# A change to a kernel

A Trainium2 kernel in Tile. Each change is traced through the code before it is run; then its result is given, and at the end why.

## The inputs

From the reference program:

~~~python
D_MODEL = 1024
BATCH = 1
SEQ = 512
DEPTH = 1
D_FF = 2816
RMS_EPS = 1e-6
N_DIR = 2
D_HYENA = 512
HYENA_ORDER = 2
HYENA_BANDS = 16
HYENA_EMB = 2 * HYENA_BANDS + 1
HYENA_FFN = 64
HYENA_MIN_DECAY = abs(math.log(1e-2)) / 1.5
HYENA_MAX_DECAY = abs(math.log(1e-2)) / 0.3
FILTER_EPS = 1e-6
D_RWKV = 512
RWKV_HEAD = 64
RWKV_HEADS = D_RWKV // RWKV_HEAD
DECAY_LORA = 64
AAA_LORA = 64
GATE_LORA = 160
GN_EPS = 64e-5
N_HY_IN = 3 * D_HYENA
N_RW_IN = 3 * D_RWKV + N_DIR * (DECAY_LORA + AAA_LORA) + GATE_LORA
N_GATE = 2 * D_MODEL
N_IN = N_HY_IN + N_RW_IN + N_GATE
DEPTH_2 = 2
N_A = DEPTH_2 // 2
N_B = DEPTH_2 - N_A
A_HEADS = 8
A_QK_DIM = D_MODEL // 2 // A_HEADS
A_V_DIM = D_MODEL // A_HEADS
A_QK_W = A_HEADS * A_QK_DIM
A_V_W = A_HEADS * A_V_DIM
A_IN_WIDTH = 2 * A_QK_W + A_V_W + 2 * A_HEADS + A_V_W
A_CHUNK = 128
B_HEADS = 8
B_Q_LORA = 384
B_KV_LORA = 256
B_NOPE = 128
B_ROPE = 64
B_V = 128
B_QBLOCK = 128
ROPE_THETA = 10000.0
D_FF_2 = 4 * D_MODEL
EPS = 1e-6
def setup_inputs(seed=0):
    out = dict(first_inputs(seed))
    for name, value in second_inputs(seed + 1).items():
        if name != "x":
            out[name + "_2"] = value
    return out
def setup_inputs(seed=0):
    import zlib
    import numpy as np
    out = dict(_drawn_inputs(seed))
    spreads = {}
    factors = {'rw_w2': 3.657,
     'rw_k_k': 5.124,
     'rw_k_a': 3.487,
     'rw_ln_w': 4.85,
     'rw_ln_b': 8.0,
     'ffn2_norm': 3.066,
     'norm_g_2': 3.071,
     'a_head_g_2': 8.0,
     'kv_ada_b_2': 3.66,
     'kv_norm_g_2': 8.0,
     'kv_latent_g_2': 8.0,
     'b_q_latent_g_2': 8.0}
    for name, (base, spread) in spreads.items():
        noise = np.random.default_rng([zlib.crc32(name.encode()), seed]).standard_normal(out[name].shape)
        drawn = base * np.exp(spread * noise) if base else spread * noise
        out[name] = __import__('jax').numpy.asarray(drawn.astype(out[name].dtype))
    for name, factor in factors.items():
        out[name] = (out[name] * factor).astype(out[name].dtype)
    return out
~~~

## The kernel

This version passes the check below. Parts that the changes do not touch are left out, as marked.

~~~python
import itertools
import math
from contextlib import ExitStack
import numpy as np
import concourse.bacc as bacc
import concourse.bass as bass
import concourse.tile as tile
from concourse import mybir
from concourse.bass_utils import run_bass_kernel_spmd
F32 = mybir.dt.float32
F32R = mybir.dt.float32r
I32 = mybir.dt.int32
AF = mybir.ActivationFunctionType
ALU = mybir.AluOpType
AX = mybir.AxisListType
PSUM = bass.MemoryType.PSUM
DRAM = bass.MemoryType.DRAM
EXP_HALF = math.exp(-0.5)
TWO_PI = 2.0 * math.pi
EVEN_ODD = np.concatenate([np.arange(0, 512, 2), np.arange(1, 512, 2)])
HALVES = (slice(0, 256), slice(256, 512))
_VECS = [
# ... lines 23 to 27 left out
_COL = {}
# ... lines 29 to 32 left out
N_COLS = _n
_CST = [
# ... lines 35 to 37 left out
_CS = {}
# ... lines 39 to 42 left out
N_CST = _n
N_EARLY = _CS["inv"]
def _columns(v):
    v = np.asarray(v).reshape(-1)
    pad = -len(v) % 128
    if pad:
        v = np.concatenate([v, np.zeros(pad, v.dtype)])
    return v.reshape(-1, 128).T
def _pad_cols(w, n):
    return np.concatenate([w, np.zeros(w.shape[:-1] + (n - w.shape[-1],), w.dtype)], axis=-1)
def _blocks(w):
    k, m = w.shape
    return np.ascontiguousarray(w.reshape(k // 128, 128, m // 128, 128).transpose(2, 1, 0, 3))
def _flat(w):
    b = _blocks(w)
    return np.ascontiguousarray(b.transpose(1, 0, 2, 3).reshape(128, -1, 128))
def _wide(w):
    k, m = w.shape
    return np.ascontiguousarray(w.reshape(k // 256, 2, 128, m // 512, 512).transpose(3, 0, 2, 1, 4))
def _constants():
    c = np.zeros((128, N_CST), np.float64)
    def put(name, v):
        v = np.asarray(v)
        c[: v.shape[0], _CS[name]: _CS[name] + v.shape[1]] = v
    i = np.arange(128)
    put("ident", np.eye(128))
    put("blk", (i[:, None] // 64 == i[None] // 64))
    same = i[:, None] // 64 == i[None] // 64
    put("tri", np.concatenate([
        same & (i[:, None] <= i[None]), same & (i[:, None] >= i[None])], 1))
    s, t = i[:, None] % 64, np.arange(64)[None]
    sign = np.where(i[:, None] < 64, -1.0, 1.0)
    put("mab", np.concatenate([sign * (s < t), sign * (s > t)], 1))
    put("mrb", np.concatenate([s <= t, s >= t], 1))
    put("i64", s == t)
    put("negt", -(EVEN_ODD / 511.0).reshape(4, 128).T)
    put("inv", np.tile((10000.0 ** (-np.arange(32) / 32.0))[:, None], (4, 1)))
    put("sgn", np.where(i // 32 % 2 == 0, -1.0, 1.0)[:, None])
    put("cmask", i[:, None] <= i[None])
    put("cneg", np.where(i[None] <= i[:, None], 0.0, -1e30))
    f, n = np.arange(256)[None], EVEN_ODD[:, None]
    half = TWO_PI * (f + 0.5) * (n + 0.5) / 1024.0
# ... lines 85 to 94 left out
def _arrays(p):
# ... lines 96 to 134 left out
    a["b_out"] = _blocks(f["b_w_out_2"][0])
    a["mlp1"] = np.stack([_blocks(w) for w in f["mlp_w1_2"]])
    a["mlp2"] = np.stack([_blocks(w) for w in f["mlp_w2_2"]])
    a["ada"] = np.concatenate([
# ... lines 139 to 151 left out
class _Pool:
    def __init__(s, K, name, side):
        s.K = K
        s.cm = K.tc.tile_pool(name=name, bufs=1, side=side, reuse_waits="tile")
        s.pool = s.cm.__enter__()
    def t(s, tag, bufs=1, dt=F32, shape=(128, 512)):
        s.K.n += 1
        return s.pool.tile(list(shape), dt, name=f"{tag}{s.K.n}", tag=tag, bufs=bufs)
    def pair(s, tag, bufs=1):
        t = s.t(tag, bufs, F32R, (128, 2, 512))
        return t[:, 0, :], t[:, 1, :]
    def load(s, tag, bufs, src, rows=128):
        t = s.t(tag, bufs)
        s.K.nc.sync.dma_start(t[0:rows, :], src)
        return t
    def close(s):
        s.cm.__exit__(None, None, None)
def _run(steps):
    for _ in steps:
        pass
def _step(side, n):
    for _ in range(n):
        next(side, None)
class _Kernel:
    NRAW, NW, NHOLD, NMM, NSM = 3, 3, 5, 4, 4
    def __init__(s, tc, nc, a, ctx):
        s.tc, s.nc, s.a, s.n = tc, nc, a, 0
        s.cp = ctx.enter_context(tc.tile_pool(name="const", bufs=1))
        s.pp = ctx.enter_context(tc.tile_pool(name="ps", bufs=1, space=PSUM))
        s.dp = ctx.enter_context(tc.tile_pool(name="dr", bufs=1, space=DRAM))
# ... lines 182 to 190 left out
    def mm(s):
        s.n += 1
        return s.pp.tile([128, 512], F32, name=f"mm{s.n}", tag="mm", bufs=s.NMM)
    def sm(s):
        s.n += 1
        return s.pp.tile([128, 512], F32, name=f"sm{s.n}", tag="sm", bufs=s.NSM)
    def const(s, shape, dt=F32):
        s.n += 1
        return s.cp.tile(list(shape), dt, name=f"c{s.n}")
    def dram(s, shape, dt=F32):
        s.n += 1
        return s.dp.tile(list(shape), dt, name=f"d{s.n}")
    def pool(s, name, side="left"):
        return _Pool(s, name, side)
    def col(s, name, k=0):
        o = _COL[name] + k
        return s.cols[:, o:o + 1]
    def cs(s, name, lo=0, hi=None):
        w, o, c = dict(_CST)[name], _CS[name], s.cst
        if o >= N_EARLY:
            o, c = o - N_EARLY, s.cst2
        return c[:, o + lo:o + (w if hi is None else hi)]
    def late(s, X):
        s.cst2 = X.t("cst2", shape=(128, N_CST - N_EARLY))
        s.nc.scalar.dma_start(s.cst2[:, :], s.a["cst"][:, N_EARLY:])
    def wload(s, ap, hold=False):
        nc = s.nc
        k = ap.shape[1]
        raw = s.wp.t("wr", s.NRAW, F32, (128, 8, 128))
        hi, lo = [(s.hp if hold else s.wp).t(n, s.NHOLD if hold else s.NW, F32R, (128, 8, 128)) for n in ("wh", "wl")]
        nc.sync.dma_start(raw[:, 0:k, :], ap)
        nc.scalar.copy(hi[:, 0:k, :], raw[:, 0:k, :])
        nc.vector.tensor_tensor(lo[:, 0:k, :], raw[:, 0:k, :], hi[:, 0:k, :].bitcast(F32), ALU.subtract)
        return hi, lo
    def split(s, src, pair, scale=None):
        nc = s.nc
        hi, lo = pair
        if scale is None:
            nc.scalar.copy(hi, src)
            nc.vector.tensor_tensor(lo, src, hi.bitcast(F32), ALU.subtract)
        else:
            nc.scalar.activation(hi, src, AF.Copy, scale=scale)
            nc.vector.scalar_tensor_tensor(lo, src, scale, hi.bitcast(F32), ALU.mult, ALU.subtract)
        return pair
    def mac(s, ps, w, x, start, stop):
        nc = s.nc
        (whi, wlo), (xhi, xlo) = w, x
        nc.tensor.matmul(ps, whi, xhi, start=start, stop=False)
        nc.tensor.matmul(ps, whi, xlo, start=False, stop=False)
        nc.tensor.matmul(ps, wlo, xhi, start=False, stop=stop)
    def linear(s, ps, ap, xs):
        n = ap.shape[1]
        parts = -(-n // 8)
        step = -(-n // parts)
        ws = [s.wload(ap[:, i:min(i + step, n)]) for i in range(0, n, step)]
        for k in range(n):
            hi, lo = ws[k // step]
            s.mac(ps, (hi[:, k % step, :], lo[:, k % step, :]), xs[k], k == 0, k == n - 1)
    def columns(s, blocks, xs, put):
        for m, ap in enumerate(blocks):
            ps = s.mm()
            s.linear(ps[:, :], ap, xs)
            put(m, slice(0, 512), ps[:, :])
    def weights(s):
        s.n += 1
        s.gp = s.pool(f"xg{s.n}", "right")
        s.xg, s.rg = [s.gp.pair("xg", 8) for _ in range(8)], s.gp.t("rg")
        s.wp = s.pool(f"w{s.n}", "right")
    def unweights(s):
        s.wp.close()
        s.gp.close()
    def hold(s, side="right"):
        s.n += 1
        s.hp = s.pool(f"hold{s.n}", side)
    def unhold(s):
        s.hp.close()
    def project(s, blocks, xs, put, then):
        ws = []
        for ts in HALVES:
            for m, ap in enumerate(blocks):
                if len(ws) == m:
                    ws.append(s.wload(ap, m < s.NHOLD))
                ps, (hi, lo) = s.mm(), ws[m]
                for k in range(len(xs)):
                    s.mac(ps[:, ts], (hi[:, k, :], lo[:, k, :]), [z[:, ts] for z in xs[k]], k == 0, k == len(xs) - 1)
                put(m, ts, ps[:, ts])
            then(ts)
    def lead(s, blocks, xs, hold=True, between=None):
        ws = [s.wload(ap, hold) for ap in blocks]
        ps = [s.mm() if hold and i < s.NMM else s.sm() for i in range(len(blocks))]
        for ts in HALVES:
            for k in range(len(xs)):
                for (hi, lo), p in zip(ws, ps):
                    s.mac(p[:, ts], (hi[:, k, :], lo[:, k, :]), [z[:, ts] for z in xs[k]], k == 0, k == len(xs) - 1)
            if between and ts == HALVES[0]:
                between()
        return ps
    def flat(s, ap):
        n, w = ap.shape[1], None
        for i in range(n):
            if i % 8 == 0:
                w = s.wload(ap[:, i:min(i + 8, n)])
            yield w[0][:, i % 8, :], w[1][:, i % 8, :]
    def wide(s, ap, xs):
        nc = s.nc
        kc = ap.shape[1]
        for n in range(ap.shape[0]):
            ps = [s.mm() for _ in range(4)]
            for i in range(kc):
                whi, wlo = [w.rearrange("p a b -> p (a b)").rearrange("p (k m) -> p k m", k=2) for w in s.wload(
                    ap[n, i].rearrange("p k (a b) -> p (k a) b", a=4))]
                for j in range(2):
                    k = 2 * i + j
                    for t in range(4):
                        ts = slice(128 * t, 128 * t + 128)
                        s.mac(ps[t][:, :], (xs[k][0][:, ts], xs[k][1][:, ts]), (whi[:, j, :], wlo[:, j, :]),
                              k == 0, k == 2 * kc - 1)
            for t in range(4):
                yield n, t, ps[t]
    def rstd(s, P, acc, n, eps=0, ones=None, tag="rs"):
        nc = s.nc
        ps = s.sm()
        nc.tensor.matmul(ps[:, :], s.ones[:, :] if ones is None else ones, acc[:, :], start=True, stop=True)
        r = P.t(tag)
        nc.scalar.activation(r[:, :], ps[:, :], AF.Sqrt, scale=1.0 / n, bias=s.eps[:, eps:eps + 1])
        nc.vector.reciprocal(r[:, :], r[:, :])
        return r
    def sumsq(s, P, acc, src, tag="sq"):
        nc = s.nc
        sq = P.t(tag, 2)
        nc.scalar.activation(sq[:, :], src, AF.Square)
        if acc is not None:
            nc.gpsimd.tensor_tensor(sq[:, :], acc[:, :], sq[:, :], ALU.add)
        return sq
    def squares(s, P, xs, ts, n, out):
        nc, acc = s.nc, [None, None]
        for k, x in enumerate(xs):
            q, eng = k % 2, (nc.vector, nc.gpsimd)[k % 2]
            sq = P.t("sa" if acc[q] is None else "sq", 4, shape=(128, 256))
# ... lines 330 to 335 left out
        ps = s.sm()
        acc = [t for t in acc if t is not None]
        for i, t in enumerate(acc):
            nc.tensor.matmul(ps[:, 0:256], s.ones[:, :], t[:, :], start=i == 0, stop=i == len(acc) - 1)
        nc.scalar.activation(out, ps[:, 0:256], AF.Sqrt, scale=1.0 / n, bias=s.eps[:, 0:1])
        nc.vector.reciprocal(out, out)
    def prep(s, P, x, gname):
        def half(ts):
            for k in range(8):
                s.split(x[k][:, ts], [z[:, ts] for z in s.xg[k]], s.col(gname, k))
            _run(s.squares(P, x, ts, 1024, s.rg[:, ts]))
        return half
    def normed(s, P, x, gname):
        nc, rs = s.nc, s.rg
        def half(ts):
            _run(s.squares(P, x, ts, 1024, rs[:, ts]))
            for k in range(8):
                t = P.t("g2", 3, shape=(128, 256))
                nc.vector.scalar_tensor_tensor(t[:, :], x[k][:, ts], s.col(gname, k), rs[:, ts], ALU.mult, ALU.mult)
                s.split(t[:, :], [z[:, ts] for z in s.xg[k]])
        return half
    def shifted(s, P, x, rs, mods, ts):
        nc = s.nc
        for k in range(8):
            t = P.t("g2", 3, shape=(128, 256))
            sc, sh = mods[0][:, k:k + 1], mods[1][:, k:k + 1]
            hi, lo = [z[:, ts] for z in s.xg[k]]
            nc.vector.scalar_tensor_tensor(t[:, :], x[k][:, ts], sc, rs[:, ts], ALU.mult, ALU.mult)
            nc.scalar.activation(hi, t[:, :], AF.Identity, bias=sh)
            nc.vector.scalar_tensor_tensor(lo, t[:, :], sh, hi.bitcast(F32), ALU.add, ALU.subtract)
    def modulated(s, P, x, mods):
        rs = P.t("rs", 2)
        def half(ts):
            _run(s.squares(P, x, ts, 1024, rs[:, ts]))
            s.shifted(P, x, rs, mods, ts)
        return rs, half
    def residual(s, P, x, y, gcol, ts):
        nc = s.nc
        rs = P.t("rs", 2)
        _run(s.squares(P, y, ts, 1024, rs[:, ts]))
        for k in range(8):
            t = P.t("g2", 3, shape=(128, 256))
            nc.vector.scalar_tensor_tensor(t[:, :], y[k][:, ts], gcol[:, k:k + 1], rs[:, ts], ALU.mult, ALU.mult)
            (nc.vector, nc.gpsimd)[k % 3 == 0].tensor_tensor(x[k][:, ts], x[k][:, ts], t[:, :], ALU.add)
    def mlp(s, X, x, l, gcol, follow, beside=None):
        nc, a = s.nc, s.a
        hs = s.xg
        first = s.lead([a["mlp1"][l, f] for f in range(5)], hs)
        s.unhold()
        P = s.pool(f"mlp{l}")
        y = [P.t("y", 8) for _ in range(8)]
        side = iter(beside() if beside else ())
        for q in range(4):
            h = []
            for f in range(8 * q, 8 * q + 8):
                if f < len(first):
                    ps = first[f]
                else:
                    ps = s.sm() if f == len(first) else s.mm()
                    s.linear(ps[:, :], a["mlp1"][l, f], hs)
                t = P.t("r", 3)
                nc.scalar.activation(t[:, :], ps[:, :], AF.Relu)
                nc.gpsimd.tensor_tensor(t[:, :], t[:, :], t[:, :], ALU.mult)
                h.append(s.split(t[:, :], P.pair("h", 8)))
                _step(side, 2 if f > 7 else 0)
            def put(m, ts, ps):
                if q == 0:
                    nc.scalar.copy(y[m][:, ts], ps)
                else:
                    nc.vector.tensor_tensor(y[m][:, ts], y[m][:, ts], ps, ALU.add)
                _step(side, 2)
            w = [a["mlp2"][l, m, :, 8 * q:8 * q + 8] for m in range(8)]
            if q < 3:
                s.columns(w, h, put)
            else:
                for _ in side:
                    pass
                s.hold()
                out, after = follow()
                def then(ts):
                    s.residual(X, x, y, gcol, ts)
                    after(ts)
                s.project(w, h, put, then)
        P.close()
        return out
    def ffn(s, X, x, wgu, wdn, follow, beside=None, rate=2, first=None, groups=(8, 7, 7)):
        nc, xg, rs = s.nc, s.xg, s.rg
        f0, first = 0, first or s.lead([wgu[f, j] for f in range(2) for j in range(2)], xg)
        s.unhold()
        P = s.pool("ffn")
        side = iter(beside() if beside else ())
        for n in groups:
            h = []
            for f in range(f0, f0 + n):
                if 2 * f < len(first):
                    pg, pu = first[2 * f:2 * f + 2]
                else:
                    pg, pu = [s.sm() if 2 * f == len(first) else s.mm() for _ in range(2)]
                    s.linear(pg[:, :], wgu[f, 0], xg)
                    s.linear(pu[:, :], wgu[f, 1], xg)
                t1, t2 = P.t("g", 2), P.t("up", 2)
                nc.vector.tensor_tensor(t1[:, :], pg[:, :], rs[:, :], ALU.mult)
                nc.scalar.activation(t1[:, :], t1[:, :], AF.Silu)
                nc.vector.tensor_tensor(t2[:, :], pu[:, :], rs[:, :], ALU.mult)
                nc.gpsimd.tensor_tensor(t1[:, :], t1[:, :], t2[:, :], ALU.mult)
                h.append(s.split(t1[:, :], P.pair("h", max(groups))))
                _step(side, rate if f > 5 else 0)
            def put(m, ts, ps):
                nc.vector.scalar_tensor_tensor(x[m][:, ts], ps, 0.5, x[m][:, ts], ALU.mult, ALU.add)
                _step(side, rate)
            w = [wdn[m, :, f0:f0 + n] for m in range(8)]
            f0 += n
            if f0 < 22:
                s.columns(w, h, put)
            else:
                for _ in side:
                    pass
                s.hold()
                out, after = follow()
                s.project(w, h, put, after)
        P.close()
        return out
def _reduce(K, ang, n):
    nc = K.nc
    big = 12582912.0
    nc.vector.tensor_scalar(n, ang, 1.0 / TWO_PI, big, ALU.mult, ALU.add)
    nc.vector.tensor_scalar(n, n, big, None, ALU.subtract)
    c1 = 6.28125
    c2 = float((np.array([TWO_PI - c1], np.float32).view(np.uint32) & np.uint32(0xFFFFF000)).view(np.float32)[0])
    c3 = float(np.float32(TWO_PI - c1 - c2))
    for c in (c1, c2, c3):
        nc.vector.scalar_tensor_tensor(ang, n, -c, ang, ALU.mult, ALU.add)
def _sin(K, ang):
    lim = 3.1415925
    K.nc.vector.tensor_scalar(ang, ang, lim, -lim, ALU.min, ALU.max)
    K.nc.scalar.activation(ang, ang, AF.Sin)
def _dft(K, P, j, shape, width=1536):
    raw = P.t("kt", shape=(128, width))[:, 0:1024]
    K.nc.sync.dma_start(raw, K.a["dft"][j])
    pair = [P.t(f"dft{j}", 2, F32R, (128, 1024)) for _ in range(2)]
    K.split(raw, [t[:, :] for t in pair])
    return [t.rearrange("p (k n) -> p k n", k=shape) for t in pair]
def _filters(K, kd):
    nc, a = K.nc, K.a
    P = K.pool("filters", "right")
# ... lines 481 to 485 left out
    ps = K.sm()
# ... lines 487 to 492 left out
    ps = K.sm()
# ... lines 494 to 500 left out
    for o in range(2):
        for hf in range(2):
# ... lines 503 to 510 left out
            for m in range(4):
# ... lines 512 to 524 left out
                for op in (ALU.add, ALU.subtract):
                    t = P.t("pqr", 2, shape=(128, 256))
                    nc.gpsimd.tensor_tensor(t[:, :], e[:, 0, :], e[:, 1, :], op)
                    pr = P.t("pq", 8, F32R, (128, 2, 256))
                    pq.append(K.split(t[:, :], (pr[:, 0, :], pr[:, 1, :])))
                yield
            yield
# ... lines 532 to 541 left out
            for f in range(2):
                eo = []
                for e in range(2):
                    ps = K.sm()
                    for ri, mat in enumerate((c0, s0)):
                        for m in range(2):
                            K.mac(ps[:, 256 * ri:256 * ri + 256], [z[:, 2 * e + m, 128 * f:128 * f + 128] for z in mat],
                                  pq[2 * (2 * e + m) + ri], m == 0, m == 1)
                    eo.append(ps)
                od, kt = P.t("od"), P.t("kt", shape=(128, 1536)).rearrange("p (j r c) -> p j r c", j=2, r=3)
                nc.scalar.copy(od[:, :], eo[1][:, :])
                for j, op in enumerate((ALU.add, ALU.subtract)):
                    nc.vector.tensor_tensor(kt[:, j, 0:2, :], eo[0].rearrange("p (r c) -> p r c", r=2),
                                            od.rearrange("p (r c) -> p r c", r=2), op)
# ... lines 556 to 561 left out
def _win_rest(K, P, ud, gd):
    nc, a = K.nc, K.a
    for m in range(12):
        ps = K.mm()
        K.linear(ps[:, :], a["w_in"][16 + m], K.xg)
        u = P.t("u", 2)
        nc.scalar.activation(u[:, :], ps[:, :], AF.Identity, scale=K.col("hcw", 12 + m), bias=K.col("hcb", m))
# ... lines 569 to 571 left out
    for m in range(16):
        ps = K.mm()
        K.linear(ps[:, :], a["w_in"][28 + m], K.xg)
        u = P.t("u", 2)
        nc.scalar.activation(u[:, :], ps[:, :], AF.Sigmoid)
        nc.sync.dma_start(gd[m], u[:, :])
def _hyena(K, P, D, mats, ud, kd, yd):
# ... lines 579 to 581 left out
    def zpair():
        Q, bufs = next(ring)
        t = Q.t("zt", bufs, F32R, (128, 2, 256))
        return t[:, 0, :], t[:, 1, :]
    def tok(src):
        for tt in range(4):
            ps = K.mm()
            o = 256 * (tt % 2) + tt // 2
            for p in range(2):
                nc.tensor.transpose(ps[:, 128 * p:128 * p + 128], src[p][:, o:o + 255:2], K.cs("ident"))
            yield tt, ps[:, 0:256]
    def spectrum(o, hf, zt):
        out = []
        for f in range(2):
# ... lines 596 to 599 left out
            for e in range(2):
                ps = K.mm()
                for ri, mat in enumerate((cm, sn)):
                    for k in range(2):
                        K.mac(ps[:, 256 * ri:256 * ri + 256], [z[:, 2 * e + k, 128 * f:128 * f + 128] for z in mat],
                              zt[2 * e + k], k == 0, k == 1)
                eo.append(ps)
            od = P.t("od")
            nc.scalar.copy(od[:, :], eo[1][:, :])
            ys = []
            for j, op in enumerate((ALU.add, ALU.subtract)):
                v, ms = P.t("v", 2), [P.t("m", 2) for _ in range(2)]
                nc.vector.tensor_tensor(v[:, :], eo[0][:, :], od[:, :], op)
                for r, m in enumerate(ms):
                    nc.vector.tensor_tensor(
                        m[:, :], v[:, :], kt[:, j, 256 * r:256 * r + 512], ALU.mult)
                for r, m in enumerate(ms):
                    nc.vector.tensor_tensor(v[:, 256 * r:256 * r + 256], m[:, 0:256], m[:, 256:512],
                                            ALU.add if r else ALU.subtract)
                ys.append(v)
            ab = []
            for op in (ALU.add, ALU.subtract):
                t = P.t("m", 2)
                nc.vector.tensor_tensor(t[:, :], ys[0][:, :], ys[1][:, :], op)
                ab.append(K.split(t[:, :], P.pair("ab", 8)))
            out.append(ab)
        return out
    def values(hf):
        u = D.t("kt", shape=(128, 1024)).rearrange("p (h t) -> p h t", h=2)
        for p in range(2):
            nc.sync.dma_start(u[:, p, :], ud[8 + 2 * hf + p])
        return [u[:, p, :] for p in range(2)]
    def channels(hf):
# ... lines 633 to 638 left out
        for tt, pt in tok([P.load("ut", 2, ud[2 * hf + p]) for p in range(2)]):
            x1t = P.t("x1t", 4, shape=(128, 256))
            nc.scalar.copy(x1t[:, :], pt)
            ps = K.mm()[:, 0:256]
            for f in range(2):
                for ri, mat in enumerate((ci, si)):
                    K.mac(ps, [z[:, f, 128 * tt:128 * tt + 128] for z in mat],
                          [z[:, 256 * ri:256 * ri + 256] for z in ab[f][tt // 2]], f + ri == 0, f + ri == 2)
            nc.vector.tensor_tensor(x1t[:, :], ps, x1t[:, :], ALU.mult)
            zt.append(K.split(x1t[:, :], zpair()))
        yield
        ab = spectrum(1, hf, zt)
        yield
        for p in range(2):
            x2 = P.load("ut", 2, ud[4 + 2 * hf + p])
            ps = K.mm()
            for e in range(2):
                for f in range(2):
                    for ri, mat in enumerate((ci, si)):
                        o = 256 * ri + 128 * p
                        K.mac(ps[:, 256 * e:256 * e + 256], [z[:, o:o + 128] for z in ab[f][e]],
                              [z[:, f, 256 * e:256 * e + 256] for z in mat], f + ri == 0, f + ri == 2)
            z = P.t("v", 2)
# ... lines 662 to 665 left out
    for _ in range(4):
        for z in steps:
            next(z, None)
def _c8(x):
    return x.rearrange("p (c t) -> p c t", c=8)
def _rwkv_in(K, P1, F, first, order, rd, sd):
    nc, a = K.nc, K.a
    c0 = F.t("c0", shape=(128, 16))
# ... lines 674 to 676 left out
    tdad = {}
    for i, m in enumerate(order):
        if i < len(first):
            ps = first[i]
        else:
            ps = K.mm()
            K.linear(ps[:, :], a["w_in"][m], K.xg)
        u = F.t(f"tdad{m}") if m in (12, 13) else P1.t("u", 2)
        nc.scalar.activation(u[:, :], ps[:, :], AF.Copy, scale=c0[:, m:m + 1])
# ... lines 686 to 709 left out
    def __init__(s, d):
        s.d = d
        s.order = list(range(8)) if d == 0 else list(range(7, -1, -1))
        s.b1, b2 = (0, 1) if d == 0 else (1, 0)
        s.r1, s.r2 = slice(32 * s.b1, 32 * s.b1 + 32), slice(32 * b2, 32 * b2 + 32)
def _rwkv_front(K, P, F, D, td, ad, rd, kd):
# ... lines 716 to 724 left out
    for p in range(4):
        r, k, kk = [F.load(n, 1, rd[j + p])[:, :] for n, j in (("lr", 0), ("lk", 4), ("lkk", 16))]
        ps = K.sm()
# ... lines 728 to 751 left out
        A, B = P.t("ar", 4, shape=(128, 8, 2, 64)), P.t("bk", 4, shape=(128, 8, 2, 64))
# ... lines 753 to 759 left out
        if d:
# ... lines 761 to 763 left out
            nc.sync.dma_start(kd[p], kr[:, :])
        D.ar.append(A)
        D.bk.append(B)
        ga, gr = P.t("ga", 4, shape=(128, 16, 64)), P.t("gr", 4, shape=(128, 16, 64))
# ... lines 768 to 801 left out
def _rwkv_back(K, P, D, rd, y0):
    nc, a, d, r1, r2 = K.nc, K.a, D.d, D.r1, D.r2
    vts, bts = [], []
    for p in range(4):
# ... lines 806 to 817 left out
        ps = K.sm()
# ... lines 819 to 821 left out
        ps = K.sm()
# ... lines 823 to 828 left out
            def u8(x):
                return x.rearrange("p (u t) -> p u t", u=8)
# ... lines 831 to 862 left out
        for c in range(8):
            for hh in range(2):
                hs = slice(64 * hh, 64 * hh + 64)
                u = 2 * c + hh
                nc.tensor.matmul(pz[hs, 64 * c:64 * c + 64], ga[0:64, u, :], gr[0:64, u, :], start=True, stop=True)
                nc.tensor.matmul(pm[hs, 64 * c:64 * c + 64], ga[0:64, u, :], bt[0:64, u, :], start=True, stop=True)
        nc.vector.tensor_tensor(A[:, :, 1, :], _c8(pz[:, :]), A[:, :, 1, :], ALU.add)
        nc.vector.tensor_tensor(A[:, :, 0, :], _c8(pm[:, :]), K.cs("i64").unsqueeze(1).to_broadcast([128, 8, 64]), ALU.add)
        vts.append(vt)
        bts.append(bt)
    st = [[None] for _ in range(4)]
    for n, c in enumerate(D.order[:-1]):
        for p in range(4):
            ps = K.sm()
            for hh in range(2):
                hs = slice(64 * hh, 64 * hh + 64)
                u = 2 * c + hh
                nc.tensor.matmul(ps[hs, 0:64], bts[p][:, u, :], vts[p][:, u, :], start=True, stop=n == 0)
                if n:
                    nc.tensor.matmul(ps[hs, 0:64], D.ar[p][hs, c, 0, :], st[p][n][hs, :], start=False, stop=True)
            z = P.t(f"st{p}", 7, shape=(128, 64))
            nc.vector.tensor_scalar(z[:, :], ps[:, 0:64], D.pc[:, 8 * p + c:8 * p + c + 1], None, ALU.mult)
            st[p].append(z)
    for p in range(4):
        ps = K.sm()
        for n, c in enumerate(D.order):
            for hh in range(2):
                hs = slice(64 * hh, 64 * hh + 64)
                u = 2 * c + hh
                nc.tensor.matmul(ps[hs, 64 * c:64 * c + 64], vts[p][:, u, :], D.gr[p][:, u, :], start=True, stop=n == 0)
                if n:
                    nc.tensor.matmul(ps[hs, 64 * c:64 * c + 64], st[p][n][hs, :], D.ar[p][hs, c, 1, :],
                                     start=False, stop=True)
        y = P.t("t1")
        if d == 0:
# ... lines 898 to 903 left out
def _rwkv_tail(K, T, p, y, rd, sd, kd):
# ... lines 905 to 912 left out
    ps = K.sm()
# ... lines 914 to 917 left out
    ps = K.sm()
    nc.tensor.matmul(ps[:, :], br[:, :], kr[:, :], start=True, stop=True)
    nc.vector.tensor_tensor(v[:, :], ps[:, :], v[:, :], ALU.mult)
    ps, r = K.sm(), T.t("rv", 2, shape=(128, 8))
# ... lines 922 to 925 left out
    gate = K.sm()
    nc.tensor.matmul(gate[:, :], g0[:, 128 * p:128 * p + 128], s0[:, :], start=True, stop=False)
    nc.tensor.matmul(gate[:, :], g1[0:32, 128 * p:128 * p + 128], s1[0:32, :], start=False, stop=True)
    ps = K.sm()
    for j in range(4):
# ... lines 931 to 936 left out
    nc.vector.tensor_tensor(z[:, :], z[:, :], gate[:, :], ALU.mult)
    K.split(z[:, :], K.xg[4 + p])
def _mixer(K, xd, kd):
    nc, a = K.nc, K.a
    gd, ud, yh, y0, rd, sd, kr = [K.dram([n, 128, 512]) for n in (16, 12, 4, 4, 20, 2, 4)]
    order = (12, 13, 4, 0, 8, 5, 1, 9, 6, 2, 10, 7, 3, 11, 14, 15)
    first = K.lead([a["w_in"][m] for m in order[:5]], K.xg)
    K.unhold()
    P1, R, F = K.pool("win", "right"), K.pool("rwkv"), K.pool("front")
    low = _rwkv_in(K, P1, F, first, order, rd, sd)
    fwd, bwd = _Dir(0), _Dir(1)
    _rwkv_front(K, R, F, fwd, *low, rd, kr)
    for _ in _rwkv_back(K, R, fwd, rd, y0):
# ... lines 950 to 952 left out
    D = K.pool("dft")
# ... lines 954 to 957 left out
    C = K.pool("conv", "right")
# ... lines 959 to 961 left out
    T = K.pool("tail")
    K.weights()
    M1 = K.pool("merge1", "right")
    for p in range(4):
        K.split(M1.load("g", 8, yh[p])[:, :], K.xg[p])
    def gated(P, j, m, name, bufs):
        g = P.load("g", bufs, gd[8 * j + m])
        ps = K.mm()
        K.linear(ps[:, :], a[name][m], K.xg[4 * j:4 * j + 4])
        nc.vector.tensor_tensor(g[:, :], g[:, :], ps[:, :], ALU.mult)
        return g
# ... lines 973 to 977 left out
    X = K.pool("x")
    K.hold("left")
    M = K.pool("merge2")
    x = [X.load("x", 8, xd[k]) for k in range(8)]
    merged = []
    for m in range(8):
        g = gated(M, 1, m, "rw_out", 3)
        nc.vector.tensor_tensor(g[:, :], g[:, :], hy[m][:, :], ALU.add)
        merged.append(K.split(g[:, :], K.xg[m] if m < 4 else M.pair("merged", 4)))
    M1.close()
    def put(m, ts, ps):
        nc.vector.tensor_tensor(x[m][:, ts], x[m][:, ts], ps, ALU.add)
    half = K.prep(X, x, "g2")
    K.project([a["w_out"][m] for m in range(8)], merged, put, half)
    M.close()
    return x, X
def _rotary(K, Y, P):
    nc = K.nc
    K.sin, K.cos = Y.t("sin"), Y.t("cos")
# ... lines 997 to 1007 left out
def _ada(K, X, mods, layer, Y=None):
    nc, a = K.nc, K.a
    P = K.pool(f"ada{layer}", "right")
# ... lines 1011 to 1015 left out
    for g4 in range(groups):
        accs = []
        for j in range(4):
            acc = P.t("acc", 4)
            for k in range(8):
# ... lines 1021 to 1028 left out
                if k % 2:
                    yield
            accs.append(acc)
        ps = K.sm()
        for j in range(4):
# ... lines 1034 to 1046 left out
    def part(i):
        return raw[:, 8 * i:8 * i + 8]
    def times(x, g, plus):
        t = X.t("modc", 9, shape=(128, 8))
        nc.vector.scalar_tensor_tensor(t[:, :], x, plus, K.cols[:, g:g + 8], ALU.add, ALU.mult)
        return t
    n = _COL["ng"] + 32 * layer
    mods.append((times(part(1), n, 1.0), part(0), times(part(2), n + 8, 0.0),
                 times(part(4), n + 16, 1.0), part(3), times(part(5), n + 24, 0.0)))
    if layer == 1:
        mods.append((times(part(7), _COL["kvg"], 1.0), part(6)))
def _mlstm(K, X, x, gcol, follow):
    nc, a = K.nc, K.a
    hs = K.xg
    first = K.lead([a["aw_g"][0]] + [a["aw_qk"][m] for m in range(4)], hs)
    K.unhold()
    P = K.pool("mlstm")
    ps = first[0]
    ig, lf, e, mn = P.t("mx", 2), P.t("wt", 2), P.t("mx", 2), P.t("wt", 2)
    fs = slice(32, 40)
# ... lines 1067 to 1070 left out
    nc.scalar.activation(e[fs, :], e[fs, :], AF.Ln, bias=1.0)
    nc.vector.tensor_scalar(mn[fs, :], lf[fs, :], 0.0, None, ALU.min)
    nc.vector.tensor_tensor(mn[fs, :], mn[fs, :], e[fs, :], ALU.subtract)
    lft = P.t("lft", shape=(128, 4, 8))
# ... lines 1075 to 1107 left out
    for m in range(8):
        if m < 4:
            ps = first[1 + m]
        else:
            ps = K.mm()
            K.linear(ps[:, :], a["aw_qk"][m], hs)
        t = P.t("qk", 8)
        nc.scalar.activation(t[:, :], ps[:, :], AF.Copy, scale=1.0 if m < 4 else 0.125)
        qk.append(t)
    vt = [P.t("v", 4, shape=(128, 8, 129)) for _ in range(4)]
    for t in range(4):
        nc.gpsimd.memset(vt[t][:, :, 128:129], 1.0)
    for n, t, ps in K.wide(a["aw_v"], hs):
        nc.scalar.copy(vt[t][:, 4 * n:4 * n + 4, 0:128], ps.rearrange("p (h e) -> p h e", h=4))
    og = []
    for m in range(8):
        ps = K.mm()
        K.linear(ps[:, :], a["aw_o"][m], hs)
        t = P.t("og", 8)
        nc.scalar.activation(t[:, :], ps[:, :], AF.Sigmoid)
        og.append(t)
    hn = [P.t("hn", 4, shape=(128, 8, 128)) for _ in range(4)]
    def finish(h0, n, small):
        den, ssq, sc = [small[:, i, 0:n, :] for i in range(3)]
        nc.vector.tensor_tensor(den, den, ent[:, h0:h0 + n, :], ALU.max)
        nc.vector.reciprocal(den, den)
        nc.vector.tensor_tensor(sc, den, den, ALU.mult)
        nc.vector.tensor_tensor(sc, sc, ssq, ALU.mult)
        nc.scalar.activation(sc, sc, AF.Sqrt, scale=1.0 / 128, bias=K.eps[:, 0:1])
        nc.vector.reciprocal(sc, sc)
        nc.vector.tensor_tensor(sc, sc, den, ALU.mult)
        for i in range(n):
            h, ps = h0 + i, K.sm()
            for t in range(4):
                nc.vector.tensor_scalar(hn[t][:, h, :], hn[t][:, h, :], sc[:, i, t:t + 1], None, ALU.mult)
                nc.tensor.transpose(ps[:, 128 * t:128 * t + 128], hn[t][:, h, :], K.cs("ident"))
            t2 = P.t("t2", 2)
            nc.vector.scalar_tensor_tensor(t2[:, :], ps[:, :], K.col("hg", h), og[h][:, :], ALU.mult, ALU.mult)
            K.split(t2[:, :], K.xg[h])
    def scores(h):
        hp = slice(64 * (h % 2), 64 * (h % 2) + 64)
        q, k = qk[h // 2], qk[4 + h // 2]
        pb = K.sm()
        nc.tensor.matmul(pb[:, :], sel[:, h, :], mp[:, :], start=True, stop=True)
        ss = []
        for j in range(4):
            o = 128 * j
            ps = K.mm()
            nc.tensor.matmul(ps[:, o:512], k[hp, o:o + 128], q[hp, o:512], start=True, stop=True)
            wt, st = P.t("wt", 2), P.t(f"ss{j}", 2, shape=(128, 512 - o))
            nc.scalar.activation(wt[:, o:512], pb[:, o:512], AF.Exp, scale=-1.0, bias=gt[:, j, h:h + 1])
            nc.vector.scalar_tensor_tensor(st[:, :], wt[:, o:512], 1.0, ps[:, o:512], ALU.min, ALU.mult)
            nc.gpsimd.tensor_tensor(st[:, 0:128], st[:, 0:128], K.cs("cmask"), ALU.mult)
            ss.append(st)
        return ss
    groups, ss, small = {0: 3, 3: 3, 6: 2}, scores(0), None
    for h in range(8):
        nxt = scores(h + 1) if h < 7 else None
        done = None
        if h in groups:
            done = (h0, groups[h0], small) if h else None
            h0, small = h, P.t("small", 2, shape=(128, 3, 4, 4))
        for t in range(4):
            ps = K.sm()
            for j in range(t + 1):
                nc.tensor.matmul(ps[:, 0:129], ss[j][:, 128 * (t - j):128 * (t - j) + 128], vt[j][:, h, :],
                                 start=j == 0, stop=j == t)
            nc.scalar.copy(hn[t][:, h, :], ps[:, 0:128])
            nc.scalar.activation(small[:, 0, h - h0, t:t + 1], ps[:, 128:129], AF.Abs)
            sq = P.t("sqh", 2, shape=(128, 128))
            nc.scalar.activation(sq[:, :], hn[t][:, h, :], AF.Square, accum_out=small[:, 1, h - h0, t:t + 1])
        ss = nxt
        if done:
            finish(*done)
    finish(h0, groups[h0], small)
    P.close()
    return _out(K, X, x, a["aw_out"], gcol, follow)
def _out(K, X, x, w, gcol, follow):
    P = K.pool("out")
    y = [P.t("y", 8) for _ in range(8)]
    K.hold()
    def put(m, ts, ps):
        K.nc.scalar.copy(y[m][:, ts], ps)
    out, after = follow()
    def then(ts):
        K.residual(X, x, y, gcol, ts)
        after(ts)
    K.project([w[m] for m in range(8)], K.xg, put, then)
    P.close()
    return out
def _mla(K, X, x, rs, mods, gcol, follow):
    nc, a = K.nc, K.a
    kva = K.lead([a["kv_a"][m] for m in (2, 3, 0, 1)], K.xg)
    for ts in HALVES:
        K.shifted(X, x, rs, mods, ts)
    K.unhold()
    P = K.pool("mla")
    def rotate(pa, pb, out):
        t = P.t("pe", 3)
        nc.vector.tensor_tensor(out, pa, K.cos[:, :], ALU.mult)
        nc.vector.tensor_tensor(t[:, :], pb, K.sin[:, :], ALU.mult)
        nc.gpsimd.tensor_tensor(out, out, t[:, :], ALU.add)
    def latent(products, gname, out):
        n, cs, rs = len(products), [], P.t("rl")
        for ps in products:
            t = P.t("lat", 3)
            nc.scalar.copy(t[:, :], ps[:, :])
            cs.append(t)
        stats = [K.squares(X, cs, ts, 128 * n, rs[:, ts]) for ts in HALVES]
        for z in stats:
            next(z)
        yield
        for z in stats:
            _run(z)
        for m in range(n):
            nc.vector.scalar_tensor_tensor(cs[m][:, :], cs[m][:, :], K.col(gname, m), rs[:, :], ALU.mult, ALU.mult)
            t = P.t("pt", 2, F32R, (128, 1280)) if n == 2 else P.t("latp", 3, F32R, (128, 1024))
            out.append(K.split(cs[m][:, :], (t[:, 0:512], t[:, 512:1024])))
    kr = P.t("kr")
    rotate(kva[0][:, :], kva[1][:, :], kr[:, :])
    ckv, cq = [], []
    steps = latent(kva[2:], "klg", ckv)
    next(steps)
    qa = K.lead([a["q_a"][m] for m in range(3)], K.xg, False, lambda: _run(steps))
    steps = latent(qa, "qlg", cq)
    next(steps)
    kn, w = [], K.flat(a["kv_n"])
    for h in range(8):
        ps = K.mm()
        for k in range(2):
            K.mac(ps[:, :], next(w), ckv[k], k == 0, k == 1)
        t = P.t("kn", 8)
        nc.scalar.copy(t[:, :], ps[:, :])
        kn.append(t)
        if h == 7:
            _run(steps)
    vt = [P.t("v", 4, shape=(128, 1024)) for _ in range(4)]
    for n, t, ps in K.wide(a["kv_v"], ckv):
        nc.scalar.copy(vt[t][:, 512 * n:512 * n + 512], ps[:, :])
    qn, w = [], K.flat(a["q_b"])
    for h in range(8):
        ps = K.mm()
        for k in range(3):
            K.mac(ps[:, :], next(w), cq[k], k == 0, k == 2)
        t = P.t("qn", 8)
        nc.scalar.copy(t[:, :], ps[:, :])
        qn.append(t)
    qa, qr = [], []
    for m in range(8):
        ps = K.mm()
        for k in range(3):
            K.mac(ps[:, :], next(w), cq[k], k == 0, k == 2)
        if m < 4:
            t = P.t("qr", 4)
            nc.scalar.copy(t[:, :], ps[:, :])
            qr.append(t)
        else:
            t = qr[m - 4]
            rotate(t[:, :], ps[:, :], t[:, :])
    scale = 192.0 ** -0.5
    def probabilities(h):
# ... lines 1269 to 1271 left out
        for t in range(4):
            n, ts = 128 * t + 128, slice(128 * t, 128 * t + 128)
            ps = K.mm()
            nc.tensor.matmul(ps[:, 0:n], qn[h][:, ts], kn[h][:, 0:n], start=True, stop=False)
            nc.tensor.matmul(ps[:, 0:n], qr[h // 2][hp, ts], kr[hp, 0:n], start=False, stop=True)
            nc.vector.tensor_tensor(ps[:, ts], ps[:, ts], K.cs("cneg"), ALU.add)
            mx, sm = P.t("mxs", 4, shape=(128, 1)), P.t("sum", 4, shape=(128, 1))
# ... lines 1279 to 1283 left out
            nc.vector.tensor_scalar(pe[:, :], pe[:, :], sm[:, :], None, ALU.mult)
            out.append(pe)
        return out
    nxt = probabilities(0)
    for h in range(8):
# ... lines 1289 to 1297 left out
        ps = K.sm()
# ... lines 1299 to 1301 left out
        nc.scalar.copy(t2[:, :], ps[:, :])
        K.split(t2[:, :], K.xg[h])
    P.close()
    return _out(K, X, x, a["b_out"], gcol, follow)
def _program(tc, nc, a, out):
    with ExitStack() as ctx:
        K = _Kernel(tc, nc, a, ctx)
        mods = []
        K.weights()
        F = K.pool("x1")
        x = [F.t("x", 8) for _ in range(8)]
        K.hold()
        gu = a["ffn1_gu"]
        for ts in HALVES:
            for k in range(8):
                nc.sync.dma_start(x[k][:, ts], a["x"][k, :, ts])
            for k in range(8):
                K.split(x[k][:, ts], [z[:, ts] for z in K.xg[k]], K.col("g1", k))
            if ts == HALVES[0]:
                ws = [K.wload(gu[f, j], True) for f in range(2) for j in range(2)]
        stats = [K.squares(F, x, ts, 1024, K.rg[:, ts]) for ts in HALVES]
        for z in stats:
            next(z)
        first = [K.mm() for _ in ws]
        for ts, z in zip(HALVES, stats):
            for (hi, lo), p in zip(ws, first):
                for k in range(8):
                    K.mac(p[:, ts], (hi[:, k, :], lo[:, k, :]), [z[:, ts] for z in K.xg[k]], k == 0, k == 7)
            _run(z)
        def mixer():
            xd, half = K.dram([8, 128, 512]), K.normed(F, x, "gm")
            def after(ts):
                half(ts)
                for k in range(8):
                    nc.sync.dma_start(xd[k, :, ts], x[k][:, ts])
            return xd, after
        kd = K.dram([2, 2, 2, 128, 1536])
        xd = K.ffn(F, x, a["ffn1_gu"], a["ffn1_dn"], mixer, lambda: _filters(K, kd), 1, first)
        F.close()
        x, X = _mixer(K, xd, kd)
        K.late(X)
        def layer0():
            rs, half = K.modulated(X, x, mods[0])
            rf = X.t("rs", 2)
            def after(ts):
                _run(K.squares(X, x, ts, 1024, rf[:, ts]))
                for k in range(8):
                    nc.vector.scalar_tensor_tensor(x[k][:, ts], x[k][:, ts], K.col("gf", k), rf[:, ts], ALU.mult, ALU.mult)
                half(ts)
            return rs, after
        def layer1():
            return K.modulated(X, x, mods[2])
        def end():
            def after(ts):
                for k in range(8):
                    nc.sync.dma_start(out[k, :, ts], x[k][:, ts])
            return None, after
        K.ffn(X, x, a["ffn2_gu"], a["ffn2_dn"], layer0, lambda: _ada(K, X, mods, 0))
        _mlstm(K, X, x, mods[0][2], lambda: K.modulated(X, x, mods[0][3:5]))
        Y = K.pool("rotary")
# ... lines 1362 to 1364 left out
        K.mlp(X, x, 1, mods[1][5], end)
        K.unhold()
        X.close()
        K.unweights()
def kernel(**inputs):
    a = _arrays(inputs)
    nc = bacc.Bacc("TRN2", target_bir_lowering=False, num_devices=1)
    aps = {k: nc.dram_tensor(k, v.shape, mybir.dt.from_np(v.dtype), kind="ExternalInput").ap() for k, v in a.items()}
    out = nc.dram_tensor("out", (8, 128, 512), F32, kind="ExternalOutput").ap()
    with tile.TileContext(nc) as tc:
        _program(tc, nc, aps, out)
    r = run_bass_kernel_spmd(nc, [a], core_ids=[0])
    y = np.asarray(r.results[0]["out"]).reshape(1024, 512)
    return np.ascontiguousarray(y.T)[None]
~~~

## The check

Each version is built for the chip and then run in the instruction-level simulator with its race detector on. The run must end, and the outputs must be finite and agree with the reference within bounds. A version can fail by a data race, a semaphore race, a deadlock, NaN or inf, wrong values, a read of memory that it has not written, or a refusal by the build. The simulator fills memory that was never written with NaN and refuses most reads of bytes that still belong to an earlier tile. Tile gives a tile its slot at its first write; tiles of one tag take their slots in the order in which the code first writes them, while other ready work may be reordered; a deadlock over slots is found when the kernel is built. The race detector takes semaphore waits and drains, with what follows from them, as order. Queue order serves between TensorE's matmuls and transposes, except in the row-tile case below; on another engine it does not order a compute instruction's write after an earlier compute instruction's read, whatever the distance. It also counts as data races, when nothing orders them, two engines on one PSUM bank and 32-partition quadrant, reads included; two matmuls from different row tiles of one tiling mode into one bank and quadrant; and two Pool instructions in which different Q7 cores both read or both write the same 16 partitions, the cores being counted from each operand's start partition. A wait on an engine's compute instruction covers its earlier compute instructions. Most reads of SBUF or PSUM bytes last written under another tensor's name are refused, padding included.

## Change 1, to the kernel above

~~~diff
--- before.py
+++ after.py
@@ -238,11 +238,11 @@
         nc.tensor.matmul(ps, whi, xhi, start=start, stop=False)
         nc.tensor.matmul(ps, whi, xlo, start=False, stop=False)
         nc.tensor.matmul(ps, wlo, xhi, start=False, stop=stop)
-    def linear(s, ps, ap, xs):
+    def linear(s, ps, ap, xs, hold=False):
         n = ap.shape[1]
         parts = -(-n // 8)
         step = -(-n // parts)
-        ws = [s.wload(ap[:, i:min(i + step, n)]) for i in range(0, n, step)]
+        ws = [s.wload(ap[:, i:min(i + step, n)], hold) for i in range(0, n, step)]
         for k in range(n):
             hi, lo = ws[k // step]
             s.mac(ps, (hi[:, k % step, :], lo[:, k % step, :]), xs[k], k == 0, k == n - 1)
@@ -264,19 +264,24 @@
         s.hp = s.pool(f"hold{s.n}", side)
     def unhold(s):
         s.hp.close()
-    def project(s, blocks, xs, put, then):
+    def project(s, blocks, xs, put, then, early=0):
         ws = []
         for ts in HALVES:
-            for m, ap in enumerate(blocks):
-                if len(ws) == m:
-                    ws.append(s.wload(ap, m < s.NHOLD))
-                ps, (hi, lo) = s.mm(), ws[m]
+            m = 0
+            while m < len(blocks):
+                n = early if len(ws) < early else 1
+                while len(ws) < m + n:
+                    ws.append(s.wload(blocks[len(ws)], len(ws) >= early if early else len(ws) < s.NHOLD))
+                ps = [s.mm() for _ in range(n)]
                 for k in range(len(xs)):
-                    s.mac(ps[:, ts], (hi[:, k, :], lo[:, k, :]), [z[:, ts] for z in xs[k]], k == 0, k == len(xs) - 1)
-                put(m, ts, ps[:, ts])
+                    for p, (hi, lo) in zip(ps, ws[m:m + n]):
+                        s.mac(p[:, ts], (hi[:, k, :], lo[:, k, :]), [z[:, ts] for z in xs[k]], k == 0, k == len(xs) - 1)
+                for p in ps:
+                    put(m, ts, p[:, ts])
+                    m += 1
             then(ts)
-    def lead(s, blocks, xs, hold=True, between=None):
-        ws = [s.wload(ap, hold) for ap in blocks]
+    def lead(s, blocks, xs, hold=True, between=None, early=0):
+        ws = [s.wload(ap, hold and i >= early) for i, ap in enumerate(blocks)]
         ps = [s.mm() if hold and i < s.NMM else s.sm() for i in range(len(blocks))]
         for ts in HALVES:
             for k in range(len(xs)):
@@ -380,8 +385,7 @@
     def mlp(s, X, x, l, gcol, follow, beside=None):
         nc, a = s.nc, s.a
         hs = s.xg
-        first = s.lead([a["mlp1"][l, f] for f in range(5)], hs)
-        s.unhold()
+        first = s.lead([a["mlp1"][l, f] for f in range(5)], hs, early=s.NW)
         P = s.pool(f"mlp{l}")
         y = [P.t("y", 8) for _ in range(8)]
         side = iter(beside() if beside else ())
@@ -392,7 +396,9 @@
                     ps = first[f]
                 else:
                     ps = s.sm() if f == len(first) else s.mm()
-                    s.linear(ps[:, :], a["mlp1"][l, f], hs)
+                    s.linear(ps[:, :], a["mlp1"][l, f], hs, f < 8)
+                    if f == 7:
+                        s.unhold()
                 t = P.t("r", 3)
                 nc.scalar.activation(t[:, :], ps[:, :], AF.Relu)
                 nc.gpsimd.tensor_tensor(t[:, :], t[:, :], t[:, :], ALU.mult)
@@ -415,7 +421,7 @@
                 def then(ts):
                     s.residual(X, x, y, gcol, ts)
                     after(ts)
-                s.project(w, h, put, then)
+                s.project(w, h, put, then, 2)
         P.close()
         return out
     def ffn(s, X, x, wgu, wdn, follow, beside=None, rate=2, first=None, groups=(8, 7, 7)):
@@ -1192,7 +1198,7 @@
     def then(ts):
         K.residual(X, x, y, gcol, ts)
         after(ts)
-    K.project([w[m] for m in range(8)], K.xg, put, then)
+    K.project([w[m] for m in range(8)], K.xg, put, then, K.NW)
     P.close()
     return out
 def _mla(K, X, x, rs, mods, gcol, follow):
~~~

### Trace

1. The hunks, in order.
- `linear`: a `hold` flag goes to `wload`, which picks pool `s.hp` (5 slots per tag) or `s.wp` (3 slots) for tags "wh" and "wl".
- `project`: new `early`; the first `early` blocks run together in `early` PSUM tiles of tag "mm"; the hold rule becomes `len(ws) >= early`.
- `lead`: blocks below `early` load from `wp`.
- `mlp`: the lead uses `early=s.NW` (3); `s.unhold()` after the lead is removed, so pool `mlp{l}` opens while `hp` is open.
- `mlp` loop: `linear` holds for `f < 8`; `unhold` moves to `f == 7`.
- `mlp` last group: `project(..., 2)`.
- `_out`: `project(..., K.NW)`.

2. Defaults. With `early=0`: `len(ws) < 0` is false, so `n = 1`. The conditional parses as `(len(ws) >= early) if early else (len(ws) < s.NHOLD)`, evaluated before the append with `len(ws) == m`, which is the old rule. `lead` gets `hold and i >= 0`, equal to `hold`. The calls in `ffn`, `_mixer`, `_mlstm` and `_mla` emit the same instructions as before.

3. `project` in `_out`, `early = 3`, eight blocks.
- First half, m = 0: `len(ws) = 0 < 3`, n = 3. Blocks 0, 1, 2 load with hold false and take all 3 `wp` slots of "wh" and of "wl". Three "mm" tiles of 4 are used, each PSUM tile padded to its own bank, so the interleaved `start=True` matmuls clear separate banks. `put` runs for m = 0, 1, 2 with `ps[0..2]`, matching `ws[0:3]`.
- m = 3 to 7: n = 1, `len(ws) >= 3` is true, five `hp` tiles in 5 slots.
- Second half: `len(ws) = 8`, n = 1, no loads, `ws[m:m+1]` for m = 0 to 7.
Three plus five tiles live across both halves, against 3 plus 5 slots. The count fits exactly. Does `then(ts)` load weights in between? `residual` and the printed `modulated` half call no `wload`. The earlier `wp` tiles (from `linear`, `wide`, `flat`) have their last matmul before this projection's matmuls, so their slots come free.

4. `project` in `mlp`, `early = 2`, eight blocks `w = [... for m in range(8)]`.
- First half, m = 0: n = 2. Blocks 0 and 1 go to `wp`, 2 of 3 slots.
- m = 2: `len(ws) = 2`, `2 >= 2` true, `hp` tile 1.
- m = 3, 4, 5, 6: `hp` tiles 2, 3, 4, 5. All 5 slots of "wh" and "wl" are now taken.
- m = 7: `7 >= 2` true, `hp` tile 6.
The allocation line is `(s.hp if hold else s.wp).t(n, s.NHOLD if hold else s.NW, ...)` with `NHOLD = 5`. The passing code held blocks 0 to 4 and put 5 to 7 in `wp`, a split of 5 and 3. The new split is 6 and 2. The pool is fresh: `s.hold()` stands just before `follow()`.

5. Can the sixth tile get a slot? Its first write is `nc.scalar.copy(hi[:, 0:k, :], raw[:, 0:k, :])` for block 7. It needs one of the tiles of blocks 2 to 6 released. Each of these stays in `ws` and is read again in the second half by `s.mac(p[:, ts], (hi[:, k, :], lo[:, k, :]), ...)` with `ts = slice(256, 512)`. The earliest release is block 2's, after the second-half matmuls of m = 2.

6. Could those second-half matmuls be run ahead of block 7's first-half matmuls? Their data (`h`, the weights of block 2) is ready, so data does not stop them. The PSUM tag decides. The "mm" tiles in code order: first half m = 0 to 7 are tiles 1 to 8, second half m = 0, 1, 2 are tiles 9, 10, 11. Tiles of one tag are first written in the order the code writes them. Tile 8 is first written by `nc.tensor.matmul(ps, whi, xhi, start=start, stop=False)`, which reads block 7's `hi`. Tile 11 is first written only after tile 8. The cycle:
- block 7's copy waits for a "wh" slot in `hp`;
- the slot waits for the second-half matmuls of block 2, into tile 11;
- tile 11 waits for the first write of tile 8;
- that write reads block 7's `hi`.
The same holds for blocks 3 to 6 (tiles 12 to 15) and for tag "wl". The idle third `wp` slot belongs to another pool and cannot serve. No schedule breaks the cycle. The printed call `K.mlp(X, x, 1, mods[1][5], end)` reaches this branch at q = 3.

7. `lead` in `mlp`, `early = 3`, five blocks. Blocks 0 to 2 use `wp`, 3 slots, released by the second half of `_out`'s projection at m = 0, 1, 2. Blocks 3 and 4 use `hp` as its tiles 6 and 7, waiting for `_out`'s blocks 3 and 4, whose last reads come earlier in the code and need nothing from the lead. The PSUM line is unchanged: four "mm" tiles and one "sm" tile. No cycle forms here.

8. The loop for f = 5, 6, 7. `linear` is called with hold true, one part of 8 chunks each, giving `hp` tiles 8, 9, 10, which take the slots of `_out`'s blocks 5 to 7. Five tiles of this call are in `hp`, within 5 slots. `f == 7` occurs only at q = 0 and `7 >= len(first) = 5`, so `unhold` runs once. From f = 8 `hold` is false and the closed pool is not named again until `s.hold()`. Pool sides: `hp` is "right", `mlp{l}` is "left", so closing `hp` first leaves the left side untouched. `beside()` is first stepped by `_step(side, 2)` in `put` at q = 0, after the close, if it is a generator; the lines that pass `beside` and most of `_ada` are left out.

9. Space. Pools `hp` and `mlp{l}` now overlap: `hp` is 2 × 5 × 4 KiB = 40 KiB, `mlp` is y 16 + r 6 + h 32 = 54 KiB per partition. The passing code already opens `s.hold()` before `P.close()` at q = 3 with the same tags, so that pairing has been placed. The full total cannot be formed, since pool contents are left out.

10. Operands and values. No new engine, dtype or slice form appears; the weight tiles are written by `wload` under their own names before `mac` reads them. Each PSUM tile keeps its order k = 0 to 7 with `start` at k = 0, so sums are unchanged. The removed `unhold` reappears at f = 7.

11. Weighing. Steps 2, 3, 7, 8 and 10 close. Step 9 leaves a small, unprovable chance of a space or pool refusal. Steps 4 to 6 give a fault certain on every schedule: six held weight tiles must live across both halves in five slots. A deadlock over slots is found when the kernel is built, before any simulation could show a race or wrong values. The forecast is a deadlock in the last projection of `mlp`.

Verdict before the run: it deadlocks (chance of passing: 3 in 100).

### Result

The version deadlocked.

~~~text
DeadlockException: Deadlock detected!
Tile wh3078_18217 (needed by I-18220, InstTensorCopy from kernel.py::222) is waiting for a slot of tag 'wh' of pool 'hold3047' (bufs=5); all of that tag's slots are held by wh3058_18057, wh3062_18089, wh3066_18121, wh3070_18153, wh3074_18185.
Tile wr3165_18691 (needed by I-18694, InstDMACopy from kernel.py::221) is waiting for a slot of tag 'wr' of pool 'w1373' (bufs=3); all of that tag's slots are held by wr3077_18216, wr3159_18679, wr3162_18685.
If the tiles on a line above must be live at the same time, raise bufs= for their tag or give some of them another tag.
  line 1380, in kernel: with tile.TileContext(nc) as tc:
~~~

## Trying a fix

Steps 4 to 6 found this. In pool `hold3047`, `wh3058`, `wh3062`, `wh3066`, `wh3070` and `wh3074` are blocks 2 to 6, filling `bufs=5`; `wh3078` is block 7. `wr3077` is its raw tile. The repair must cap held blocks at `NHOLD`, which `early` removed.

~~~diff
--- before.py
+++ after.py
@@ -272,5 +272,5 @@
                 n = early if len(ws) < early else 1
                 while len(ws) < m + n:
-                    ws.append(s.wload(blocks[len(ws)], len(ws) >= early if early else len(ws) < s.NHOLD))
+                    ws.append(s.wload(blocks[len(ws)], early <= len(ws) < early + s.NHOLD))
                 ps = [s.mm() for _ in range(n)]
                 for k in range(len(xs)):
~~~

With `early` 2, blocks 2 to 6 take five held slots, and blocks 0, 1 and 7 take the three slots of `wp`. With 3 the split stays 3 and 5, and with 0 the old rule returns. The third `wp` tile waits only on earlier matmuls. No pool grows beyond its slots. What remains is a hidden fault from the longer life of the hold pool beside `mlp`, or from left-out lines; that risk looks small. Chance of passing: 90 in 100.

The patched version passed the check.

The run confirms that the count of held tiles was the fault and that nothing behind it fails the check; the patched version was not run on a chip. The patch cures the fault by choosing a free slot in `wp` for block 7. It adds no order and gives up no part of the change, and the paired blocks in `mlp` stay. Passing `s.NW` in `mlp`'s call of `project` would be another place to mend, not tried.

## Why change 1 failed

The deciding rule is the check's: tiles of one tag are first written in code order, so the second-half matmuls that would release a held slot cannot pass the block that waits for it. Before the change `m < s.NHOLD` bounded the held tiles by the slots of their tag, whatever the number of blocks. The new rule for a nonzero `early` has a lower bound and no upper one.

On a chip. The build stops while the instructions are being ordered, so no program exists and nothing reaches a chip.

The trace in hindsight. Step 4 decided it by counting the held tiles against `NHOLD`, and steps 5 and 6 closed the cycle through the first-write order of tag "mm". Step 8 rested on left-out lines for `beside` and `_ada`, and step 9 could not form the space total. The patched version keeps the early `lead`, the late `unhold`, `K.NW` in `_out` and the `2` in `mlp`, and it passed, so the points that steps 8 and 9 left open did not fail the check. The trace did not foresee the follow-on "wr" line.

To carry over. When a change moves the boundary that splits tiles between two pools and all of them are read again in a later pass, count each side for every call's argument against that tag's `bufs`. Under the failing rule, for a nonzero `early`, 8 minus `early` had to stay within 5 and `early` within 3.
